# A change to a kernel

A Trainium2 kernel in Tile. Each change is traced through the code before it is run; then its result is given, and at the end why.

## The inputs

From the reference program:

~~~python
D_MODEL = 1024
BATCH = 1
SEQ = 2048
DEPTH = 1
N_META = 16
D_MIX = D_MODEL
GLA_HEADS = 4
GLA_DK = D_MIX // 4 // GLA_HEADS
GLA_DV = D_MIX // 2 // GLA_HEADS
GLA_RANK = 16
GLA_TAU = 16.0
GLA_CHUNK = 64
GLA_PAD = GLA_CHUNK - N_META
SWA_HEADS = 8
SWA_KV_HEADS = 2
SWA_GROUP = SWA_HEADS // SWA_KV_HEADS
SWA_HD = D_MIX // 2 // SWA_HEADS
SWA_WINDOW = 128
SWA_BLOCK = 128
ROPE_DIM = SWA_HD // 4
ROPE_THETA = 500000.0
D_FF = 4 * D_MODEL
EPS = 1e-5
IN_SIZES = (GLA_HEADS * GLA_DK,
            GLA_HEADS * GLA_DK,
            GLA_HEADS * GLA_DV,
            GLA_HEADS * GLA_DV,
            GLA_RANK,
            SWA_HEADS * SWA_HD,
            SWA_KV_HEADS * SWA_HD,
            SWA_KV_HEADS * SWA_HD)
D_IN = sum(IN_SIZES)
kernel_name = "hybrid_gla_swa_sink_meta_layer"
_drawn_inputs = setup_inputs
def setup_inputs(seed: int = 0) -> dict:
    key = jax.random.key(seed)
    ks = jax.random.split(key, 14)
    f32 = jnp.float32
    nrm = lambda k, shape, s: jax.random.normal(k, shape, f32) * s
    return {
        "x": nrm(ks[0], (BATCH, SEQ, D_MODEL), 1.0),
        "meta_tokens": nrm(ks[1], (N_META, D_MODEL), 1.0),
        "norm_mix_w": 1.0 + nrm(ks[2], (DEPTH, D_MODEL), 0.02),
        "w_in": nrm(ks[3], (DEPTH, D_MODEL, D_IN), D_MODEL ** -0.5),
        "w_gate_up": nrm(ks[4], (DEPTH, GLA_RANK, GLA_HEADS * GLA_DK), GLA_RANK ** -0.5),
        "b_gate": nrm(ks[5], (DEPTH, GLA_HEADS * GLA_DK), 0.1),
        "gla_norm_w": 1.0 + nrm(ks[6], (DEPTH, GLA_DV), 0.02),
        "sinks": nrm(ks[7], (DEPTH, SWA_HEADS), 1.0),
        "w_out": nrm(ks[8], (DEPTH, D_MIX, D_MODEL), D_MIX ** -0.5),
        "norm_ff_w": 1.0 + nrm(ks[9], (DEPTH, D_MODEL), 0.02),
        "w_ff1": nrm(ks[10], (DEPTH, D_MODEL, D_FF), D_MODEL ** -0.5),
        "w_ff2": nrm(ks[11], (DEPTH, D_FF, D_MODEL), D_FF ** -0.5),
        "final_norm_w": 1.0 + nrm(ks[12], (D_MODEL,), 0.02),
    }
def setup_inputs(seed=0):
    import zlib
    import numpy as np
    out = dict(_drawn_inputs(seed))
    spreads = {}
    factors = {'norm_mix_w': 3.112,
     'b_gate': 2.82,
     'gla_norm_w': 6.356,
     'sinks': 64.0,
     'norm_ff_w': 10.108,
     'final_norm_w': 8.265}
    for name, (base, spread) in spreads.items():
        noise = np.random.default_rng([zlib.crc32(name.encode()), seed]).standard_normal(out[name].shape)
        drawn = base * np.exp(spread * noise) if base else spread * noise
        out[name] = __import__('jax').numpy.asarray(drawn.astype(out[name].dtype))
    for name, factor in factors.items():
        out[name] = (out[name] * factor).astype(out[name].dtype)
    return out
~~~

## The kernel

This version passes the check below. Parts that the changes do not touch are left out, as marked.

~~~python
import contextlib
import numpy as np
import concourse.bass as bass
import concourse.tile as tile
from concourse import mybir
F32 = mybir.dt.float32
F32R = mybir.dt.float32r
U8 = mybir.dt.uint8
U32 = mybir.dt.uint32
AF = mybir.ActivationFunctionType
ALU = mybir.AluOpType
PSUM = bass.MemoryType.PSUM
DRAM = bass.MemoryType.DRAM
P = 128
D = 1024
L = 2048
KT = 8
NM = 16
NB = 512
TB = L // NB
HALF = 1024
FF = 4096
EPS = 1e-5
VC = 656
VH = 328
LEVELS = (64, 32, 16, 8, 4, 2, 1)
F_SK, F_SQ, F_Q, F_K, F_R = 0, 1, 5, 7, 9
NFEAT = 13
class Layer:
    def __init__(self, tc, a, out):
# ... lines 31 to 40 stand in the diff
        nc.vector.memset(self.eps, EPS)
        self.cp = cp
    def warm_up(self):
        ps = self.px.tile([P, NB], F32, name="warm", tag="sx")
        for _ in range(12):
            self.nc.tensor.matmul(ps[:, :P], lhsT=self.ones, rhs=self.ones, start=True, stop=True)
    def more_consts(self):
        nc, a, cp = self.nc, self.a, self.cp
        t = cp.tile([P, 576], F32, name="tabs", tag="tabs")
        nc.sync.dma_start(out=t, in_=a["tabs"])
        self.ident, self.smask = t[:, 0:P], t[:, P:544]
        self.csm = t[:, 544:576].rearrange("p (a n) -> p a n", a=2)
        wide = self.np_.tile([P, len(LEVELS), 64], U32, name="lwide", tag="sq", bufs=3)
# ... lines 54 to 60 stand in the diff
    def rsqrt(self, pool, src, n, scale, out, parts=P):
        nc = self.nc
        y = pool.tile([P, NB], F32, name="ny", tag="sq", bufs=3)[:parts, :n]
        t = pool.tile([P, NB], F32, name="nt", tag="sq", bufs=3)[:parts, :n]
        nc.scalar.activation(y, src, AF.Ln, bias=self.eps[:parts], scale=scale)
        nc.scalar.activation(y, y, AF.Exp, scale=-0.5)
        nc.vector.scalar_tensor_tensor(t, src, EPS / scale, y, ALU.add, ALU.mult)
        nc.vector.scalar_tensor_tensor(t, t, -0.5 * scale, y, ALU.mult, ALU.mult)
        nc.vector.scalar_tensor_tensor(out, t, 1.5, y, ALU.add, ALU.mult)
    def sumsq_add(self, src, acc, kt, n=NB, parts=P, fast=False):
        nc = self.nc
        if kt == 0:
            nc.scalar.activation(acc, src, AF.Square)
            return
        s = self.np_.tile([P, NB], F32, name="sq", tag="sq", bufs=3)[:parts, :n]
        nc.scalar.activation(s, src, AF.Square)
        (nc.vector if fast else nc.gpsimd).tensor_tensor(acc, acc, s, ALU.add)
    def rstd_bc(self, acc, n=NB, last=None):
        nc = self.nc
        ps = self.px.tile([P, NB], F32, name="psn", tag="sx")[:, :n]
        nc.tensor.matmul(ps, lhsT=self.ones, rhs=acc, start=True, stop=last is None)
        if last is not None:
            nc.tensor.matmul(ps, lhsT=self.ones, rhs=last, start=False, stop=True)
# ... lines 84 to 88 left out
    def rstd_tok(self, accs, n, out):
# ... lines 90 to 92 left out
        for j, acc in enumerate(accs):
            nc.tensor.matmul(ps[:, j : j + 1], lhsT=acc, rhs=self.ones[:, :1], start=True, stop=True)
        self.rsqrt(self.np_, ps, m, 1.0 / D, out, parts=n)
    def split_w(self, src, n=1024):
        nc, wp = self.nc, self.wp
        raw = wp.tile([P, 1024], F32, name="raw", tag="raw")[:, :n]
        nc.sync.dma_start(out=raw, in_=src)
        wh = wp.tile([P, 1024], F32R, name="wh", tag="wh")[:, :n]
        wl = wp.tile([P, 1024], F32R, name="wl", tag="wl")[:, :n]
        nc.scalar.activation(wh, raw, AF.Copy)
        nc.vector.tensor_tensor(wl, raw, wh.bitcast(F32), ALU.subtract)
# ... lines 104 to 120 left out
    def split_scaled(self, src, w, hl):
        nc = self.nc
        h, l = hl
        nc.scalar.activation(h, src, AF.Copy, scale=w)
        nc.vector.scalar_tensor_tensor(l, src, w, h.bitcast(F32), ALU.mult, ALU.subtract)
    def mm3(self, ps, wh, wl, ah, al, first, last, skip=False):
        nc = self.nc
        nc.tensor.matmul(ps, lhsT=wh, rhs=ah, start=first, stop=False, skip_group_check=skip)
        nc.tensor.matmul(ps, lhsT=wl, rhs=ah, start=False, stop=False, skip_group_check=skip)
        nc.tensor.matmul(ps, lhsT=wh, rhs=al, start=False, stop=last, skip_group_check=skip)
    def product(self, w, act, nk=KT, k0=0, n=NB):
        wh, wl = w
        ps = self.pd.tile([P, NB], F32, name="psd", tag="d")[:, :n]
        for k in range(nk):
            c = slice((k0 + k) * P, (k0 + k + 1) * P)
            self.mm3(ps, wh[:, c], wl[:, c], *act(k), k == 0, k == nk - 1)
            if k % 4 == 3 and k != nk - 1:
                yield
        return ps
    def meta_prep(self, cp):
        nc = self.nc
# ... lines 142 to 148 stand in the diff
        for kt in range(KT):
            t = cp.tile([P, 48], F32R, name=f"um{kt}", tag=f"um{kt}")
            nc.vector.tensor_scalar(t, self.ones[:, :48], 0.0, None, ALU.mult)
            self.split_scaled(xm[:, kt, :], self.nmix[:, kt : kt + 1], (t[:, 0:NM], t[:, 32:48]))
            self.sumsq_add(xm[:, kt, :], self.macc, kt, NM)
            self.um.append(t)
    def meta_norm(self, cp):
        nc = self.nc
        self.rbm = cp.tile([P, NM], F32, name="rbm", tag="rbm")
        nc.vector.tensor_copy(self.rbm, self.rstd_bc(self.macc, NM))
        self.rtm = cp.tile([NM, 1], F32, name="rtm", tag="rtm")
        self.rstd_tok([self.macc], NM, self.rtm)
    def rope(self, sp, raw, cs, n):
        nc = self.nc
        sw = sp.tile([P, NB], F32, name="sw", tag="sw", bufs=1)[:, :n]
        nc.vector.stream_shuffle(sw, raw, [(q + 8) % 16 if q < 16 else q for q in range(32)])
        nc.gpsimd.tensor_tensor(sw, sw, cs[:, 1, :], ALU.mult)
        nc.vector.tensor_tensor(raw, raw, cs[:, 0, :], ALU.mult)
        nc.vector.tensor_tensor(raw, raw, sw, ALU.add)
    def in_prep(self, blk, between=()):
# ... lines 169 to 171 left out
        for kt in range(0, KT, 2):
# ... lines 173 to 183 left out
    def in_proj(self, hf, sp):
# ... lines 185 to 192 left out
        def evac(f, nb, ps):
            st = sp.tile([P, NB], F32, name="st", tag="st", bufs=3)
            if F_Q <= f < F_K:
                nc.vector.scalar_tensor_tensor(st, ps, 0.125, rb[nb], ALU.mult, ALU.mult)
            else:
                nc.vector.tensor_tensor(st, ps, rb[nb], ALU.mult)
            if f < F_Q:
                self.rope(sp, st, cs[nb], NB)
            nc.sync.dma_start(out=self.feat[2 * hf + nb, :, f, :], in_=st)
        def meta_features(f, w):
            wh, wl = w
            ps = self.pd.tile([P, NB], F32, name="psd", tag="d")[:, :48]
            for kt in range(KT):
                c = slice(kt * P, (kt + 1) * P)
                nc.tensor.matmul(ps, lhsT=wh[:, c], rhs=self.um[kt], start=kt == 0, stop=False)
                nc.tensor.matmul(ps, lhsT=wl[:, c], rhs=self.um[kt], start=False, stop=kt == KT - 1)
            dst = self.m_sk if f == F_SK else self.m_k[:, f - F_K, :]
            nc.vector.tensor_copy(dst, ps[:, 32:48])
            nc.vector.tensor_tensor(dst, dst, ps[:, 0:NM], ALU.add)
            nc.vector.tensor_tensor(dst, dst, self.rbm, ALU.mult)
            if f == F_SK:
                self.rope(sp, dst, self.csm, NM)
        def features(f):
            w = weights(f)
            for nb in range(2):
                ps = yield from self.product(w, lambda k: u[nb][k])
# ... lines 219 to 223 left out
        def values(ch):
# ... lines 225 to 227 left out
            if hf == 0:
                ps = self.pd.tile([P, NB], F32, name="psd", tag="d")[:48, :VH]
                for kt in range(KT):
                    wh, wl = (t[:, (kt % 3) * VH : (kt % 3 + 1) * VH] for t in ws[kt // 3])
                    nc.tensor.matmul(ps, lhsT=self.um[kt], rhs=wh, start=kt == 0, stop=False)
                    nc.tensor.matmul(ps, lhsT=self.um[kt], rhs=wl, start=False, stop=kt == KT - 1)
                mv = self.m_v[:, ch * VH : (ch + 1) * VH]
                nc.scalar.activation(mv, ps[32:48], AF.Copy)
                nc.vector.tensor_tensor(mv, mv, ps[:NM], ALU.add)
                nc.vector.tensor_scalar(mv, mv, self.rtm, None, ALU.mult)
            for j0 in range(0, 8, 2):
                pss = [self.pd.tile([P, NB], F32, name="psd", tag="d")[:, :VH] for _ in range(2)]
                for k0, k1 in ((0, 3), (3, 6), (6, 8)):
                    for j, ps in zip((j0, j0 + 1), pss):
                        c = slice((j % 4) * P, (j % 4 + 1) * P)
                        for kt in range(k0, k1):
# ... lines 244 to 247 left out
                            nc.tensor.matmul(ps, lhsT=al, rhs=wh, start=False, stop=kt == KT - 1)
                    if k0 == 3:
                        yield
                for j, ps in zip((j0, j0 + 1), pss):
                    st = sp.tile([P, NB], F32, name="st", tag="st", bufs=3)[:, :VH]
                    nc.scalar.activation(st, ps, AF.Copy, scale=rt[:, j : j + 1])
# ... lines 254 to 263 left out
        for i, f in enumerate(first):
            pss.append((yield from self.product(ws[i], lambda k: u[0][k])))
# ... lines 266 to 271 left out
        if hf == 0:
            self.meta_prep(sp)
        for nb in range(2):
            t = sp.tile([P, 2, NB], F32, name="cs", tag="cs", bufs=2)
            nc.sync.dma_start(out=t, in_=a["cs"][2 * hf + nb])
            cs.append(t)
        for i, f in enumerate(first):
            ps = yield from self.product(ws[i], lambda k: u[1][k])
            if i == 0:
                rb.append(self.rstd_bc(accs[1]))
                rt = sp.tile([P, 8], F32, name="rt", tag="rt", bufs=2)
                self.rstd_tok([accs[j // 4][:, (j % 4) * P : (j % 4 + 1) * P] for j in range(8)], P, rt)
                if hf == 0:
                    self.meta_norm(sp)
            evac(f, 1, ps)
            if hf == 0 and f >= F_K:
                meta_features(f, ws[i])
            yield
        yield from features(F_K + 1)
        yield from values(0)
        yield from values(1)
        for f in range(F_SK, F_Q):
            yield from features(f)
        self.have_s = 8 * hf + 8
        for f in range(F_R, last[0]):
            yield from features(f)
        ws = [weights(f) for f in last]
        for nb in range(2):
            for i, f in enumerate(last):
                ps = yield from self.product(ws[i], lambda k: u[nb][k])
                evac(f, nb, ps)
                yield
        self.have_r = 8 * hf + 8
# ... lines 305 to 320 stand in the diff
        a, b = src[lo], src[up]
        nc.scalar.activation(kr[lo, 0, cols], a, AF.Copy)
        nc.scalar.activation(kr[up, 2, cols], b, AF.Copy)
        nc.scalar.activation(kr[up, 1, cols], a, AF.Copy)
        nc.scalar.activation(kr[lo, 3, cols], b, AF.Copy)
        h0 = kr[lo, 0, cols].bitcast(F32)
        h1 = kr[up, 2, cols].bitcast(F32)
        nc.vector.tensor_tensor(kr[lo, 1, cols], a, h0, ALU.subtract)
# ... lines 329 to 343 stand in the diff
        ft = sp.tile([P, 5, P], F32, name="ft", tag="ft")
        nc.sync.dma_start(out=ft, in_=self.feat[blk, :, F_SK:F_Q, j * P : (j + 1) * P])
        vr = sp.tile([P, P], F32, name="vr", tag="vr", bufs=2)
        nc.sync.dma_start(out=vr, in_=self.vals[b, :, 528:656])
        return ft, vr
    def swa_prep(self, b, sp, ld, vprev):
        nc = self.nc
        ft, vr = ld
        cur = 0 if b % 2 else P + NM
        self.split_keys(ft[:, 0, :], slice(cur, cur + P))
        qs = sp.tile([P, 8, P], F32R, name="qs", tag="qs")
        lo, up = slice(0, 64), slice(64, P)
        q = ft[:, 1:5, :]
        nc.scalar.activation(qs[lo, 0:4, :], q[lo], AF.Copy)
        nc.scalar.activation(qs[up, 4:8, :], q[up], AF.Copy)
        nc.vector.tensor_tensor(qs[up, 0:4, :], q[lo], qs[lo, 0:4, :].bitcast(F32), ALU.subtract)
        nc.vector.tensor_tensor(qs[lo, 4:8, :], q[up], qs[up, 4:8, :].bitcast(F32), ALU.subtract)
        vc = sp.tile([P, 2, P], F32R, name="vc", tag="vc", bufs=3)
        self.split_vals(vr, vc)
        vd = None
        if b:
            nc.vector.tensor_tensor(vprev, vr, vprev, ALU.subtract)
            vd = sp.tile([P, 2, P], F32R, name="vd", tag="vd", bufs=2)
            self.split_vals(vprev, vd)
        return qs, vc, vd
    def swa(self, sp):
# ... lines 370 to 376 stand in the diff
        vp, prev = None, None
        nxt = self.swa_prep(0, sp, ld, None)
        for b in range(nblk):
            qs, vc, vd = nxt
            vr = ld[1]
            if b + 1 < nblk:
                while self.have_s <= b + 1:
                    yield
                ld = self.swa_load(b + 1, sp)
            yield
            win = slice(P, 272) if b == 0 else slice(0, 272)
            off = P + NM if b % 2 == 0 else 0
            mask = self.smask[:, off + win.start : off + win.stop]
            oT = sp.tile([P, 4, P], F32, name="oT", tag="oT")
            lhs = [vc] if b == 0 else [prev, vd]
            pk = []
            for kv in range(2):
                pk.append((yield from self.swa_scores(kv, sp, qs, win, mask)))
            for kv in range(2):
                yield from self.swa_values(kv, sp, pk[kv], lhs, oT)
                if kv == 0 and b + 1 < nblk:
                    nxt = self.swa_prep(b + 1, sp, ld, vr)
            nc.sync.dma_start(out=self.mix[b // 4, :, 4:8, (b % 4) * P : (b % 4 + 1) * P], in_=oT)
            self.done_s = b + 1
            prev = vc
    def swa_scores(self, kv, sp, qs, win, mask):
        nc = self.nc
        w = win.stop - win.start
        p = sp.tile([P, 4, 272], F32, name="p", tag="p", bufs=2)
        st = sp.tile([P, 6, 4], F32, name="sst", tag="sst", bufs=2)
        m, nm, es, sm, rs = (st[:, i, :] for i in range(5))
        for g in range(4):
            ps = self.px.tile([P, NB], F32, name="sc", tag="sx")[:, :w]
            qh = qs[:, 4 * kv + g, :]
            nc.tensor.matmul(ps, lhsT=qh, rhs=self.kr[:, 2 * kv, win], start=True, stop=False)
            nc.tensor.matmul(ps, lhsT=qh, rhs=self.kr[:, 2 * kv + 1, win], start=False, stop=True)
            nc.vector.tensor_tensor_reduce(p[:, g, win], ps, mask, 0.125, -1e30, ALU.add, ALU.max, m[:, g : g + 1])
            if g % 2:
                yield
        hs = slice(4 * kv, 4 * kv + 4)
        nc.vector.scalar_tensor_tensor(nm, m, -1.0, self.nsink[:, hs], ALU.mult, ALU.min)
        nc.vector.tensor_tensor(es, self.sinks[:, hs], nm, ALU.add)
        nc.scalar.activation(es, es, AF.Exp)
        for g in range(4):
            nc.scalar.activation(
                p[:, g, win], p[:, g, win], AF.Exp, bias=nm[:, g : g + 1], accum_out=sm[:, g : g + 1]
            )
        nc.vector.tensor_tensor(rs, sm, es, ALU.add)
        nc.vector.reciprocal(rs, rs)
        if win.start == 0:
            nc.vector.tensor_tensor(p[:, :, 0:P], p[:, :, 0:P], p[:, :, P + NM : 272], ALU.add)
        c = slice(win.start, win.start + P + NM)
        for g in range(4):
            nc.gpsimd.tensor_scalar(p[:, g, c], p[:, g, c], rs[:, g : g + 1], 1.0, ALU.mult, ALU.mult)
        return p
# ... lines 432 to 441 stand in the diff
            nc.tensor.transpose(pt[:, g * P : (g + 1) * P], p[:, g, c0 : c0 + P], self.ident)
        ph = sp.tile([P, NB], F32R, name="ph", tag="ph")
        pl = sp.tile([P, NB], F32R, name="pl", tag="pl")
        nc.scalar.activation(ph, pt, AF.Copy)
        nc.vector.tensor_tensor(pl, pt, ph.bitcast(F32), ALU.subtract)
# ... lines 447 to 453 stand in the diff
                    tv = t.rearrange("p (a b) -> p a b", a=4)
                    nc.gpsimd.affine_select(
                        tv, tv, pattern=[[0, 4], [1, P]], compare_op=ALU.is_ge, fill=0.0, base=0, channel_multiplier=-1
                    )
                yield
                yield
                yield
            for t in (ph, pl):
                nc.tensor.matmul(pv, lhsT=v[:, kv, :], rhs=t, start=False, stop=i == len(lhs) - 1 and t is pl)
        ol = sp.tile([64, NB], F32, name="ol", tag="pl")
        nc.scalar.activation(ol, pv[64:P, :], AF.Copy)
        nc.vector.tensor_tensor(
            oT[64 * kv : 64 * kv + 64].rearrange("p a b -> p (a b)"), pv[0:64, :], ol, ALU.add
        )
        yield
    def log_sigmoid(self, z, out):
        nc = self.nc
        nc.scalar.activation(out, z, AF.Abs)
        nc.scalar.activation(out, out, AF.Exp, scale=-1.0)
        nc.scalar.activation(out, out, AF.Ln, bias=1.0)
        nc.vector.scalar_tensor_tensor(out, z, 0.0, out, ALU.min, ALU.subtract)
    def gla_setup(self, cp):
        nc = self.nc
        self.S = cp.tile([P, 2, 2, P], F32, name="S", tag="S")
# ... lines 478 to 484 stand in the diff
    def gates(self, gp, lr, n):
        nc = self.nc
        ps = self.gpsum("lr")
        nc.tensor.transpose(ps[:16, :n], lr, self.ident[:n, :n])
        nc.vector.tensor_copy(self.lrT[0:16, :n], ps[:16, :n])
        yield
        ps = self.gpsum("z")
        for hp in range(2):
            nc.tensor.matmul(
                ps[:, hp * n : (hp + 1) * n], lhsT=self.wg[:, hp * P : (hp + 1) * P], rhs=self.lrT[:, :n],
                start=True, stop=True,
            )
        B = gp.tile([P, 2 * P], F32, name="B", tag="B")[:, : 2 * n]
        g = gp.tile([P, 2 * P], F32, name="g", tag="g", bufs=1)[:, : 2 * n]
        self.log_sigmoid(ps[:, : 2 * n], g)
        for c in (slice(0, n), slice(n, 2 * n)):
            nc.vector.tensor_tensor_scan(B[:, c], self.ones[:, :n], g[:, c], 0.0, ALU.mult, ALU.add)
        return B.rearrange("p (a n) -> p a n", a=2)
    def decayed_keys(self, gp, B, k, n):
        nc = self.nc
        kt = gp.tile([P, 2, P], F32, name="kt", tag="kl", bufs=2)[:, :, :n]
        nc.gpsimd.tensor_tensor(kt, B[:, :, n - 1 : n].to_broadcast([P, 2, n]), B, ALU.subtract)
        nc.scalar.activation(kt, kt, AF.Exp, scale=1.0 / 16.0)
        nc.vector.tensor_tensor(kt, kt, k, ALU.mult)
        return kt
    def transpose_keys(self, gp, kt, n):
        nc = self.nc
        ps = self.gpsum("kT")
        for hp in range(2):
            nc.tensor.transpose(ps[:n, hp * P : (hp + 1) * P], kt[:, hp, :], self.ident)
        kT = gp.tile([P, 2 * P], F32, name="kT", tag="kT")[:n]
        nc.scalar.activation(kT, ps[:n, : 2 * P], AF.Copy)
        return kT
    def outer(self, kT, v, n):
        nc = self.nc
        ps = self.gpsum("kv")
# ... lines 521 to 533 left out
    def gla(self, gp):
# ... lines 535 to 538 left out
        B = yield from self.gates(gp, self.m_v[:, 512:528], NM)
        kt = self.decayed_keys(gp, B, self.m_k, NM)
        yield
        kT = self.transpose_keys(gp, kt, NM)
        yield
        ps = self.outer(kT, self.m_v, NM)
        for hp in range(2):
            for h in range(2):
                r = slice(64 * h, 64 * h + 64)
# ... lines 548 to 550 left out
        for b in range(nblk):
# ... lines 552 to 556 left out
            yield from self.gla_chunk(b, gp, qk, v)
            self.done_g = b + 1
    def gla_level(self, li, gp, B, k):
# ... lines 560 to 565 left out
        c = Bv[:, :, 0, s - 1 : s].to_broadcast([P, 2 * nb, s])
        E = gp.tile([P, 2, P], F32, name="E", tag="E", bufs=2)
        Ev = view(E)
        nc.gpsimd.tensor_tensor(Ev[:, :, 0, :], c, Bv[:, :, 0, :], ALU.subtract)
        nc.gpsimd.tensor_tensor(Ev[:, :, 1, :], Bv[:, :, 1, :], c, ALU.subtract)
        nc.scalar.activation(E, E, AF.Exp, scale=1.0 / 16.0)
        kl = gp.tile([P, 2, P], F32, name="kl", tag="kl", bufs=2)
        nc.gpsimd.tensor_tensor(kl, k, E, ALU.mult)
        ql = gp.tile([P, 2, 2, 64], F32, name="ql", tag="ql", bufs=2)
        qv = self.qpad.rearrange("p h a (n two s) -> p h (a n) two s", two=2, s=s)
        er = Ev[:, :, 1, :].unsqueeze(1).to_broadcast([P, 2, 2 * nb, s])
        nc.vector.tensor_tensor(
            ql.rearrange("p h a (n s) -> p h (a n) s", s=s), qv[:, :, :, 1, :], er, ALU.mult
        )
        return kl, ql
    def gla_level_mm(self, li, AT, kl, ql):
# ... lines 582 to 590 left out
        nc.vector.copy_predicated(
            av[:, :, :, 1, :], mk.unsqueeze(1).to_broadcast([P, 4, 64 // s, s]),
            ps[:, :256].rearrange("p (h n s) -> p h n s", h=4, s=s),
        )
    def gla_chunk(self, b, gp, qk, v):
        nc = self.nc
        cols = slice((b % 4) * P, (b % 4 + 1) * P)
        q, k = qk[:, 0:2, :], qk[:, 2:4, :]
        B = yield from self.gates(gp, v[:, 512:528], P)
# ... lines 600 to 602 left out
        nc.gpsimd.tensor_tensor(qkp, q, k, ALU.mult)
        yield
        ps = self.gpsum("dg")
        for hp in range(2):
            nc.tensor.matmul(ps[:, 2 * hp : 2 * hp + 2], lhsT=qkp[:, hp, :], rhs=self.hsel, start=True, stop=True)
# ... lines 608 to 610 left out
        for h in range(4):
            nc.gpsimd.tensor_scalar(AT[:, h, :], self.ident, dg[:, h : h + 1], 1.0, ALU.mult, ALU.mult)
# ... lines 613 to 621 left out
        nc.scalar.activation(eB, B, AF.Exp, scale=1.0 / 16.0)
        qB = gp.tile([P, 2, P], F32, name="qB", tag="qB", bufs=1)
        nc.gpsimd.tensor_tensor(qB, q, eB, ALU.mult)
# ... lines 625 to 629 left out
        for h in range(4):
            c = slice(h * P, (h + 1) * P)
# ... lines 632 to 639 left out
        nc.vector.tensor_scalar(vv, st[:, 0, :], 1.0 / P, EPS, ALU.mult, ALU.add)
        nc.scalar.activation(y, vv, AF.Ln)
        nc.scalar.activation(y, y, AF.Exp, scale=-0.5)
        nc.vector.tensor_tensor(t, y, y, ALU.mult)
        nc.vector.scalar_tensor_tensor(t, t, -0.5, vv, ALU.mult, ALU.mult)
        nc.vector.scalar_tensor_tensor(st[:, 1, :], t, 1.5, y, ALU.add, ALU.mult)
        nc.vector.tensor_tensor(
            o, po.rearrange("p (h c) -> p h c", h=4), st[:, 1, :].unsqueeze(2).to_broadcast([P, 4, P]), ALU.mult
# ... lines 648 to 650 left out
        for hp in range(2):
            for h in range(2):
                rr = slice(64 * h, 64 * h + 64)
                c = hp * 256 + h * P
                nc.vector.scalar_tensor_tensor(
                    self.S[rr, hp, h, :], self.S[rr, hp, h, :], eB[rr, hp, P - 1 : P], ps[rr, c : c + P],
                    ALU.mult, ALU.add,
# ... lines 658 to 666 left out
        nc.gpsimd.tensor_tensor(sg, sg, rf, ALU.mult)
        yield
        pt = self.gpsum("oT")
        for h in range(4):
            nc.tensor.transpose(pt[:, h * P : (h + 1) * P], o[:, h, :], self.ident)
        mo = gp.tile([P, 4, P], F32, name="mo", tag="o", bufs=1)
        nc.vector.scalar_tensor_tensor(mo.rearrange("p a b -> p (a b)"), pt, self.gn, sg, ALU.mult, ALU.mult)
        nc.sync.dma_start(out=self.mix[b // 4, :, 0:4, cols], in_=mo)
    def load_mix(self, blks, mx, pool=None):
        nc = self.nc
        for i, blk in enumerate(blks):
            self.need_mix(4 * blk + 4)
            mx.append([])
            for kt in range(0, KT, 2):
# ... lines 681 to 683 left out
                for k in range(2):
                    h, l = self.pair("m", F32R, pool)
                    tk = t[:, k * NB : (k + 1) * NB]
                    nc.scalar.activation(h, tk, AF.Copy)
                    nc.vector.tensor_tensor(l, tk, h.bitcast(F32), ALU.subtract)
# ... lines 689 to 693 left out
    def out_proj(self, blk, mx, halloc, acc, after=None):
        nc, a = self.nc, self.a
        hs = []
        for m in range(KT):
# ... lines 698 to 700 left out
            ps = yield from self.product(w, lambda k: mx[k])
# ... lines 702 to 706 left out
            hs.append(h)
# ... lines 708 to 710 left out
        return hs
    def acc_tile(self):
        return self.np_.tile([P, NB], F32, name="acc", tag="acc", bufs=2)
    def trunk(self, blk, ahead_of, hid_pair, last):
# ... lines 715 to 721 left out
        hs = yield from self.out_proj(blk, mx[0], self.halves("h", F32, units), accs[0])
        f = []
        for m in range(KT):
            f.append(self.pair("f"))
            self.split_scaled(hs[m], self.nff[:, m : m + 1], f[m])
        rb = []
        hid = [[None] * 4 for _ in range(8)]
        def up(ff):
            w = self.split_w(a["w1"][ff].rearrange("p k c -> p (k c)"))
            ps = yield from self.product(w, lambda k: f[k])
# ... lines 732 to 734 left out
            nc.vector.scalar_tensor_tensor(r, ps, 0.0, rb[0], ALU.max, ALU.mult)
            nc.scalar.activation(r, r, AF.Square)
            h, l = hid_pair(ff)
            nc.scalar.activation(h, r, AF.Copy)
            nc.vector.tensor_tensor(l, r, h.bitcast(F32), ALU.subtract)
            hid[ff // 4][ff % 4] = (h, l)
            yield
        def final(acc):
            rf = self.rstd_bc(acc)
            for m in range(KT):
                h = hs[m]
                nc.vector.scalar_tensor_tensor(h, h, self.nfin[:, m : m + 1], rf, ALU.mult, ALU.mult)
                nc.sync.dma_start(out=self.out[blk, :, m, :], in_=h)
        def down(g):
            if g == 7:
                accs[0] = self.acc_tile()
            for mp in range(4):
                w = self.split_w(a["w2"][g, mp].rearrange("p m k c -> p (m k c)"))
                for mi in range(2):
                    m = 2 * mp + mi
                    ps = yield from self.product(w, lambda k: hid[g][k], 4, 4 * mi)
                    nc.vector.tensor_tensor(hs[m], hs[m], ps, ALU.add)
                    if g == 7:
                        self.sumsq_add(hs[m], accs[0], m)
# ... lines 759 to 763 left out
        yield from up(0)
        for g in range(8):
            for t in range(1, 4):
                yield from up(4 * g + t)
            if g < 7:
                yield from up(4 * g + 4)
# ... lines 770 to 772 left out
            yield from down(g)
        def finish():
            final(accs[0])
        if last:
            self.left = hs, units, hid[6], hid[7]
        else:
            self.finish = finish
    def tail_pair(self, blks, ax, hb, pq):
# ... lines 781 to 786 left out
        lo_half, up_half = slice(0, NB), slice(NB, 1024)
# ... lines 788 to 792 left out
        def op_hi(n, src):
            h, l = self.unit("oh", F32R, spots[n].pop(0)), self.unit("ol", F32R, spots[n].pop(0))
            nc.scalar.activation(h, src, AF.Copy)
            for c in (lo_half, up_half):
                ops[n].append((h[:, c], l[:, c]))
            return lambda: nc.vector.tensor_tensor(l, src, h.bitcast(F32), ALU.subtract)
        def normed(t, j):
            nc.vector.tensor_tensor(two(t), two(t), rb[j].unsqueeze(1).to_broadcast([P, 2, NB]), ALU.mult)
        def scale(m, h):
            nc.scalar.activation(h, h, AF.Copy, scale=self.nff[:, m : m + 1])
        def after(j):
            done = []
            def then(m, h):
                nc.sync.dma_start(out=self.hres[j, :, m, :], in_=h)
                done.append((m, h))
                if m:
                    scale(*done[m - 1])
                if m == KT - 1:
                    scale(m, h)
# ... lines 812 to 827 left out
        for j in range(2):
            yield from self.out_proj(blks[j], mx[j], self.halves("h", F32, hu[j]), accs[j], after(j))
# ... lines 830 to 833 left out
        def w_hi(src):
            wh = self.wp.tile([P, 1024], F32R, name="wh", tag="wh")
            wl = self.wp.tile([P, 1024], F32R, name="wl", tag="wl")
            nc.scalar.activation(wh, src, AF.Copy)
            return (wh, wl), lambda: nc.vector.tensor_tensor(wl, src, wh.bitcast(F32), ALU.subtract)
# ... lines 839 to 850 left out
    ):
        nc, a = self.nc, self.a
        hs1, units1, hid6, hid7 = self.left
        lo_half, up_half = slice(0, NB), slice(NB, 1024)
        TT = nc.vector.tensor_tensor
        W = {}
# ... lines 857 to 866 left out
        def sums(j):
            r0, r1 = W[j]["r0"], W[j]["r1"]
            x = W[j]["x"] = raw_tile("x")
            TT(x[:, up_half], r0[:, lo_half], r1[:, lo_half], ALU.subtract)
            TT(r1[:, lo_half], r1[:, lo_half], r1[:, up_half], ALU.add)
            TT(x[:, lo_half], r1[:, lo_half], r0[:, lo_half], ALU.subtract)
# ... lines 873 to 878 left out
        def sum_d(j):
            r0 = W[j]["r0"]
            TT(r0[:, up_half], r0[:, up_half], W[j]["x"][:, lo_half], ALU.subtract)
        def hi_d(j):
            src = W[j]["r0"][:, up_half]
            h, l = self.pair("s4")
            nc.scalar.activation(h, src, AF.Copy)
            W[j][3] = h, l
            W[j]["lo_d"] = lambda: TT(l, src, h.bitcast(F32), ALU.subtract)
        lows = {}
        def hi(n, u, src):
            lows[n, u] = op_hi(n, src)
        b11, b21, b12, b22 = hu[0][:2], hu[0][2:], hu[1][:2], hu[1][2:]
        t1 = [None, None]
        def sum_1(u):
            t1[u] = self.unit("t1", F32, ax)
            TT(t1[u], b12[u], b11[u], ALU.subtract)
        def sum_2(u):
            TT(b11[u], b22[u], t1[u], ALU.subtract)
            hi(6, u, b11[u])
        def sum_3(u):
            TT(b12[u], b22[u], b12[u], ALU.subtract)
        def sum_4(u):
            TT(b21[u], b21[u], b11[u], ALU.subtract)
        add_up = lambda: (sums(0), sum_d(0))
        now = 0
        chain = [
# ... lines 906 to 920 left out
            (0, 0, lambda: hi(5, 0, t1[0])),
            (1.23, 0, lambda: sum_3(0)),
            (1.23, 6, lambda: W[0]["lo_b"]()),
            (0, 0, lambda: hi(5, 1, t1[1])),
# ... lines 925 to 928 left out
            (0, 0, lambda: hi(7, 0, b12[0])),
            (1.23, 5, lambda: W[0]["lo_c"]()),
            (0, 0, lambda: hi(7, 1, b12[1])),
# ... lines 932 to 936 left out
            (0, 0, lambda: hi(4, 0, b21[0])),
            (0.69, 8, lambda: W[0]["lo_d"]()),
            (0, 0, lambda: hi(4, 1, b21[1])),
# ... lines 940 to 962 left out
        for i in range(16):
# ... lines 964 to 972 left out
            for k, (h, l) in enumerate((hid6, hid7)[g]):
                c = slice((i % 2) * NB + k * P, (i % 2) * NB + (k + 1) * P)
                self.mm3(ps, wh[:, c], wl[:, c], h, l, k == 0, k == 3)
            if i == 1:
                psn = self.px.tile([P, NB], F32, name="psn", tag="sx")
                nc.tensor.matmul(psn, lhsT=self.ones, rhs=accs[1], start=True, stop=True)
# ... lines 979 to 997 left out
        def f_scale(u, i):
            h = f_state[u][:, i * NB : (i + 1) * NB]
            m = 2 * u + i
            nc.vector.scalar_tensor_tensor(h, h, self.nfin[:, m : m + 1], f_state["rf"], ALU.mult, ALU.mult)
# ... lines 1002 to 1010 left out
        def pair_product(ps, w, n, first):
            wh, wl = w
            for k, (h, l) in enumerate(ops[n]):
                c = slice(k * P, (k + 1) * P)
# ... lines 1015 to 1021 left out
        plan = (("", "0", "", "1", "aA", "s", "bBc"), ("0", "1", "a", "A", "s", "bB", "c"))
# ... lines 1023 to 1032 left out
        def close_1(o):
            o["t5"], o["t3"] = self.pair("t53", F32)
            TT(o["t5"], o["c00"], o["u2"], ALU.subtract)
            TT(o["t3"], o["c11"], o["u2"], ALU.subtract)
        def close_2(o):
            TT(o["u2"], o["c11"], o["t5"], ALU.add)
            o["t4"], _ = self.pair("t4", F32)
            TT(o["t4"], o["s"], o["u2"], ALU.subtract)
        W2 = self.second(blks, ax, hb, pq, w_hi, two)
        for j in range(16):
# ... lines 1043 to 1045 left out
            for slot, (n, b) in enumerate(((1, "b0"), (6, "b1"), (2, "b0"), (5, "b2"), (7, "b1"), (4, "b3"), (3, "b2"))):
# ... lines 1047 to 1071 left out
                elif slot == 1:
# ... lines 1073 to 1077 left out
                    nc.scalar.activation(o["s"], o["b0"], AF.Copy)
# ... lines 1079 to 1093 left out
                if "A" in todo:
# ... lines 1095 to 1116 left out
        hs, hid, ws, rest = W2.run()
        for _ in self.last_down(blks, hs, hid, ws, rest):
# ... lines 1119 to 1121 left out
    def last_down(self, blks, hs, hid, ws, rest):
        nc = self.nc
        def final(nb, c, acc, last):
# ... lines 1125 to 1127 left out
            for m in range(KT):
                h = hs[nb][m][:, c]
# ... lines 1130 to 1132 left out
                eng.tensor_tensor(o[:, m % k, :], h, rf, ALU.mult)
# ... lines 1134 to 1137 left out
        for nb, c in [(0, slice(0, NB)), (1, slice(0, 256)), (1, slice(256, NB))]:
# ... lines 1139 to 1141 left out
            def weigh(m):
                h = hs[nb][m][:, c]
                nc.scalar.activation(h, h, AF.Copy, scale=self.nfin[:, m : m + 1])
            for m in range(KT):
                ps = yield from self.product(ws[m], lambda k: tuple(t[:, c] for t in hid[k][nb]), 4, 0, n)
# ... lines 1147 to 1150 left out
                h = hs[nb][m][:, c]
                nc.vector.tensor_tensor(h, h, ps, ALU.add)
                if m == KT - 1 and tail:
# ... lines 1154 to 1165 left out
            weigh(KT - 2)
            weigh(KT - 1)
# ... lines 1168 to 1181 left out
    def run(self):
# ... lines 1183 to 1190 left out
        with (
            tc.tile_pool(name="scratch", bufs=1, space=DRAM) as dr,
            tc.tile_pool(name="const", bufs=1) as cp,
            tc.tile_pool(name="norm", bufs=1) as self.np_,
            tc.tile_pool(name="wts", bufs=3) as self.wp,
            tc.tile_pool(name="acts", bufs=16) as self.ap_,
            contextlib.ExitStack() as rest,
            tc.tile_pool(name="pd", bufs=3, space=PSUM) as self.pd,
            tc.tile_pool(name="px", bufs=2, space=PSUM) as self.px,
        ):
            self.feat = dr.tile([TB, P, NFEAT, NB], F32, name="feat", tag="feat")
            self.vals = dr.tile([L // P, P, VC], F32, name="vals", tag="vals")
            self.mix = dr.tile([TB, P, KT, NB], F32, name="mix", tag="mix")
            self.hres = dr.tile([2, P, KT, NB], F32, name="hres", tag="hres")
# ... lines 1205 to 1207 left out
            self.consts(cp)
            self.warm_up()
            with (
                tc.tile_pool(name="pm", bufs=1, space=PSUM) as self.pm,
                tc.tile_pool(name="mixc", bufs=1) as mc,
                tc.tile_pool(name="swa", bufs=1) as sp,
                tc.tile_pool(name="gla", bufs=1) as gp,
            ):
                self.swa_setup(mc)
                self.gla_setup(mc)
                self.streams = [self.gla(gp), self.swa(sp)]
                with tc.tile_pool(name="sa", bufs=1) as sa:
# ... lines 1220 to 1234 left out
            with (
                tc.tile_pool(name="ax", bufs=16) as ax,
                tc.tile_pool(name="pq", bufs=3, space=PSUM) as pq,
# ... lines 1238 to 1240 left out
class Second:
    AHEAD = 2
    ORDER = (
# ... lines 1244 to 1246 left out
        (4, 3, True, "e", ALU.subtract),
        (6, 2, False, "f", ALU.add),
        (2, 1, False, "f", ALU.subtract),
# ... lines 1250 to 1297 left out
    def load_r(self, kp, quad):
        t = self.R[kp, quad] = self.lay.unit("rw", F32, self.ax)
        src = self.a["w2q"][2 * kp : 2 * kp + 2, :, quad * NB : (quad + 1) * NB]
        self.nc.sync.dma_start(out=self.two(t), in_=src.rearrange("k p c -> p k c"))
# ... lines 1302 to 1305 left out
    def load_acc(self, name, j, odd):
        self.acc[name] = []
        for u in range(2):
            t = self.lay.unit("acc", F32)
            src = self.lay.hres[j].rearrange("p (q two) c -> p two q c", two=2)[:, odd, 2 * u : 2 * u + 2, :]
            self.nc.sync.dma_start(out=self.two(t), in_=src)
# ... lines 1312 to 1318 left out
    def split(self, src):
        nc = self.nc
        h, l = self.lay.unit("h", F32R, self.ax), self.lay.unit("l", F32R, self.ax)
        nc.scalar.activation(h, src, AF.Copy)
        nc.vector.tensor_tensor(l, src, h.bitcast(F32), ALU.subtract)
        return [(h[:, c], l[:, c]) for c in (slice(0, NB), slice(NB, 1024))]
# ... lines 1325 to 1333 left out
    def sum_3(self, kp):
        self.combine(kp, 2, 0, 2, ALU.subtract)
    def sum_2(self, kp):
        self.combine(kp, 0, 3, 0, ALU.subtract)
    def sum_4(self, kp):
        self.combine(kp, 1, 1, 0, ALU.subtract)
    def sum_acc(self, out, x, y, u):
        self.nc.vector.tensor_tensor(self.acc[out][u], self.acc[x][u], self.acc[y][u], ALU.subtract)
    def prepare(self, s):
        st = self.steps[s]
        nc = self.nc
        src = self.B[s]
        self.w[s], w_lo = self.w_hi(self.R[st["kp"], st["quad"]])
        h, l = self.lay.unit("bh", F32R, self.hb), self.lay.unit("bl", F32R)
        nc.scalar.activation(h, src, AF.Copy)
        self.b[s] = [(h[:, c], l[:, c]) for c in (slice(0, NB), slice(NB, 1024))]
        w_lo()
        nc.vector.tensor_tensor(l, src, h.bitcast(F32), ALU.subtract)
# ... lines 1352 to 1357 left out
    def run(self):
# ... lines 1359 to 1366 left out
        for s, st in enumerate(self.steps):
# ... lines 1368 to 1373 left out
            for half in range(2):
                for m in range(4):
                    c = slice(half * NB + m * P, half * NB + (m + 1) * P)
# ... lines 1377 to 1384 left out
        hs = [[None] * KT for _ in range(2)]
        for mp in range(4):
            hs[0][2 * mp], hs[0][2 * mp + 1] = tiles["c11"][mp], tiles["c21"][mp]
            hs[1][2 * mp], hs[1][2 * mp + 1] = tiles["f"][mp], tiles["e"][mp]
        rest = [lambda: evict(*read)]
        for u in range(2):
            rest.append(lambda u=u: nc.vector.tensor_tensor(acc["e"][u], acc["e"][u], acc["c21"][u], ALU.add))
            rest.append(lambda u=u: nc.vector.tensor_tensor(acc["f"][u], acc["e"][u], acc["f"][u], ALU.subtract))
        return hs, self.hid, self.ws, rest
def rope_tables(pos):
    inv = (1.0 / (np.float32(500000.0) ** (np.arange(0, 16, 2, dtype=np.float32) / np.float32(16)))).astype(np.float32)
    ang = (pos.astype(np.float32)[None, :] * inv[:, None]).astype(np.float32)
    c = np.ones((64, pos.size), np.float32)
    s = np.zeros((64, pos.size), np.float32)
    c[0:8] = c[8:16] = np.cos(ang)
    s[0:8] = -np.sin(ang)
    s[8:16] = np.sin(ang)
    return np.stack([np.tile(c, (2, 1)), np.tile(s, (2, 1))], axis=1)
def layout(inp):
    f = {k: np.asarray(v) for k, v in inp.items()}
    A = {}
    A["x"] = f["x"][0].T.reshape(KT, P, TB, NB).transpose(2, 1, 0, 3)
    A["meta"] = f["meta_tokens"].T.reshape(KT, P, NM).transpose(1, 0, 2)
    vecs = [f[n].reshape(KT, P).T for n in ("norm_mix_w", "norm_ff_w", "final_norm_w")]
    w = f["w_in"][0]
    sq = [np.concatenate([np.arange(64) + 1552 + 64 * t, np.arange(64) + 1552 + 64 * (4 + t)]) for t in range(4)]
    cols = [np.arange(2064, 2192)] + sq + [np.arange(P) + c for c in (0, 128, 256, 384, 1024, 1152, 1280, 1408)]
    A["wf"] = np.stack([w[:, c].reshape(KT, P, P).transpose(1, 0, 2) for c in cols])
    vc = np.concatenate([np.arange(512, 1024), np.arange(1536, 1552), np.arange(2192, 2320)])
    A["wv"] = w[:, vc].reshape(KT, P, 2, VH).transpose(2, 1, 0, 3)
    rows = np.concatenate([np.arange(512)] + [c - 1552 + 512 for c in sq])
    A["wo"] = f["w_out"][0][rows].reshape(KT, P, KT, P).transpose(2, 1, 0, 3)
# ... lines 1417 to 1423 stand in the diff
    neg = np.float32(-1e30)
    pv = np.where(j > i, np.float32(0), neg)
    cu = np.where(j <= i, np.float32(0), neg)
    mt = np.zeros((P, NM), np.float32)
    tabs = [np.eye(P, dtype=np.float32), cu, mt, pv, mt, cu, rope_tables(np.arange(NM)).reshape(P, 2 * NM)]
    A["tabs"] = np.concatenate(tabs, axis=1)
    lm = np.zeros((P, len(LEVELS), 64), np.uint32)
    jj = np.arange(P)
    for n, s in enumerate(LEVELS):
        for c in range(64):
            blk = c // s
            lm[:, n, c] = (jj // (2 * s) == blk) & (jj % (2 * s) < s)
    A["lmask"] = lm
# ... lines 1437 to 1443 stand in the diff
    from concourse.bass_utils import run_bass_kernel_spmd
    A = layout(inputs)
    nc = bacc.Bacc("TRN2", target_bir_lowering=False, num_devices=1)
    aps = {k: nc.dram_tensor(k, v.shape, mybir.dt.from_np(v.dtype), kind="ExternalInput").ap() for k, v in A.items()}
    out = nc.dram_tensor("out", (TB, P, KT, NB), F32, kind="ExternalOutput").ap()
    with tile.TileContext(nc) as tc:
        Layer(tc, aps, out).run()
    res = run_bass_kernel_spmd(nc, [A], core_ids=[0]).results[0]["out"]
    return np.ascontiguousarray(
        np.asarray(res).transpose(0, 3, 2, 1).reshape(1, L, D)
    )
~~~

## The check

Each version is built for the chip and then run in the instruction-level simulator with its race detector on. The run must end, and the outputs must be finite and agree with the reference within bounds. A version can fail by a data race, a semaphore race, a deadlock, NaN or inf, wrong values, a read of memory that it has not written, or a refusal by the build. The simulator fills memory that was never written with NaN and refuses most reads of bytes that still belong to an earlier tile. Tile gives a tile its slot at its first write; tiles of one tag take their slots in the order in which the code first writes them, while other ready work may be reordered; a deadlock over slots is found when the kernel is built.

## Change 1, to the kernel above

~~~diff
--- before.py
+++ after.py
@@ -31,10 +31,10 @@
         self.tc, self.nc, self.a, self.out = tc, tc.nc, a, out
     def consts(self, cp):
         nc, a = self.nc, self.a
-        t = cp.tile([P, 35], F32, name="vecs", tag="vecs")
+        t = cp.tile([P, 39], F32, name="vecs", tag="vecs")
         nc.sync.dma_start(out=t, in_=a["vecs"])
         self.nmix, self.nff, self.nfin = t[:, 0:8], t[:, 8:16], t[:, 16:24]
-        self.sinks, self.hsel, self.gn = t[:, 24:32], t[:, 32:34], t[:, 34:35]
+        self.sinks, self.hsel, self.gn, self.hmask = t[:, 24:32], t[:, 32:34], t[:, 34:35], t[:, 35:39]
         self.ones = cp.tile([P, P], F32, name="ones", tag="ones")
         nc.vector.memset(self.ones, 1.0)
         self.eps = cp.tile([P, 57], F32, name="eps", tag="eps")[:, 0:1]
@@ -54,7 +54,7 @@
         nc.sync.dma_start(out=wide, in_=a["lmask"])
         self.lmask = cp.tile([P, len(LEVELS), 64], U8, name="lmask", tag="lmask")
         nc.vector.tensor_copy(self.lmask, wide)
-        self.wg = cp.tile([17, 256], F32, name="wg", tag="wg")
+        self.wg = cp.tile([P, 256], F32, name="wg", tag="wg")
         nc.sync.dma_start(out=self.wg, in_=a["wg"])
         self.nsink = cp.tile([P, 8], F32, name="nsink", tag="nsink")
         nc.vector.tensor_scalar(self.nsink, self.sinks, -1.0, None, ALU.mult)
@@ -142,7 +142,7 @@
         self.m_sk = cp.tile([P, NM], F32, name="m_sk", tag="m_sk")
         self.m_k = cp.tile([P, 2, NM], F32, name="m_k", tag="m_k")
         self.m_v = cp.tile([NM, VC], F32, name="m_v", tag="m_v")
-        xm = cp.tile([P, KT, NM], F32, name="xm", tag="xm")
+        xm = cp.tile([P, NB], F32, name="xm", tag="sw", bufs=1)[:, : KT * NM].rearrange("p (k n) -> p k n", k=KT)
         nc.sync.dma_start(out=xm, in_=self.a["meta"])
         self.macc = cp.tile([P, NM], F32, name="macc", tag="macc")
         self.um = []
@@ -305,16 +305,15 @@
     def swa_setup(self, cp):
         nc = self.nc
         self.kr = cp.tile([P, 4, 272], F32R, name="kr", tag="kr")
-        self.vm = cp.tile([64, 2, P], F32R, name="vm", tag="vm")
-        self.ptm = cp.tile([64, NB], F32R, name="ptm", tag="ptm")
-        for c in range(4):
-            nc.vector.tensor_scalar(self.ptm[:, c * P : (c + 1) * P], self.ones[:64], 0.0, None, ALU.mult)
-        for c in range(2):
-            nc.vector.tensor_scalar(self.vm[:, c, :], self.ones[:64], 0.0, None, ALU.mult)
-    def swa_meta(self):
+        self.vm = cp.tile([P, 2, P], F32R, name="vm", tag="vm")
+        self.ptm = cp.tile([P, NB], F32R, name="ptm", tag="ptm")
+        self.pm4 = cp.tile([P, P], F32R, name="pm4", tag="pm4")
+    def swa_meta(self, sp):
         self.split_keys(self.m_sk, slice(P, P + NM))
-        for r in (0, 32):
-            self.split_vals(self.m_v[:, 528:656], self.vm[r : r + NM], shift=r)
+        t = sp.tile([P, P], F32, name="vr", tag="vr", bufs=2)
+        for r in range(0, P, NM):
+            self.nc.sync.dma_start(out=t[r : r + NM], in_=self.m_v[:, 528:656])
+        self.split_vals(t, self.vm)
     def split_keys(self, src, cols):
         nc, kr = self.nc, self.kr
         lo, up = slice(0, 64), slice(64, P)
@@ -329,15 +328,11 @@
         nc.vector.tensor_tensor(kr[up, 3, cols], b, h1, ALU.subtract)
         nc.vector.tensor_tensor(kr[up, 0, cols], a, h0, ALU.subtract)
         nc.vector.tensor_tensor(kr[lo, 2, cols], b, h1, ALU.subtract)
-    def split_vals(self, src, dst, shift=0):
+    def split_vals(self, src, dst):
         nc = self.nc
         s = src.rearrange("p (a b) -> p a b", a=2)
         nc.scalar.activation(dst[:, :, 0:64], s, AF.Copy)
-        if shift:
-            hi = self.vm[0:NM, :, 0:64].bitcast(F32)
-        else:
-            hi = dst[:, :, 0:64].bitcast(F32)
-        nc.vector.tensor_tensor(dst[:, :, 64:128], s, hi, ALU.subtract)
+        nc.vector.tensor_tensor(dst[:, :, 64:128], s, dst[:, :, 0:64].bitcast(F32), ALU.subtract)
     def swa_load(self, b, sp):
         nc = self.nc
         blk, j = b // 4, b % 4
@@ -370,7 +365,7 @@
         nc = self.nc
         while not (self.have_s and self.have_v):
             yield
-        self.swa_meta()
+        self.swa_meta(sp)
         nblk = L // P
         ld = self.swa_load(0, sp)
         yield
@@ -432,10 +427,15 @@
     def swa_values(self, kv, sp, p, lhs, oT):
         nc = self.nc
         pt = self.px.tile([P, NB], F32, name="trm", tag="sx")
+        nc.tensor.transpose(pt[0:64, 0:P], p[:, :, P : P + NM], self.ident)
+        nc.scalar.activation(self.pm4[0:64], pt[0:64, 0:P], AF.Copy)
+        nc.vector.tensor_tensor(self.pm4[64:P], pt[0:64, 0:P], self.pm4[0:64].bitcast(F32), ALU.subtract)
         for g in range(4):
-            nc.tensor.transpose(pt[:NM, g * P : (g + 1) * P], p[:, g, P : P + NM], self.ident)
-        nc.scalar.activation(self.ptm[0:NM, :], pt[:NM], AF.Copy)
-        nc.vector.tensor_tensor(self.ptm[32 : 32 + NM, :], pt[:NM], self.ptm[0:NM, :].bitcast(F32), ALU.subtract)
+            d, s = self.ptm[:, g * P : (g + 1) * P], self.pm4.bitcast(F32)
+            if g < 2:
+                nc.scalar.activation(d, s, AF.Copy, scale=self.hmask[:, g : g + 1])
+            else:
+                nc.gpsimd.tensor_scalar(d, s, self.hmask[:, g : g + 1], 1.0, ALU.mult, ALU.mult)
         pt = self.px.tile([P, NB], F32, name="tr", tag="sx")
         c0 = 0 if len(lhs) == 2 else P + NM
         for g in range(4):
@@ -447,7 +447,7 @@
         yield
         yield
         pv = self.pm.tile([P, NB], F32, name="pv", tag="pv", bufs=1)
-        nc.tensor.matmul(pv, lhsT=self.vm[:48, kv, :], rhs=self.ptm[:48, :], start=True, stop=False)
+        nc.tensor.matmul(pv, lhsT=self.vm[:, kv, :], rhs=self.ptm, start=True, stop=False)
         for i, v in enumerate(lhs):
             if i:
                 for t in (ph, pl):
@@ -478,7 +478,7 @@
         nc.gpsimd.memset(self.S, 0.0)
         self.qpad = cp.tile([P, 2, 2, P], F32, name="qpad", tag="qpad")
         nc.gpsimd.memset(self.qpad, 0.0)
-        self.lrT = cp.tile([17, P], F32, name="lrT", tag="lrT")
+        self.lrT = cp.tile([P, P], F32, name="lrT", tag="lrT")
         nc.vector.memset(self.lrT, 1.0)
     def gpsum(self, name):
         return self.pm.tile([P, NB], F32, name=name, tag="gl", bufs=2)
@@ -1417,7 +1417,7 @@
     A["w1"] = f["w_ff1"][0].reshape(KT, P, 32, P).transpose(2, 1, 0, 3)
     A["w2"] = f["w_ff2"][0].reshape(8, 4, P, 4, 2, P).transpose(0, 3, 2, 4, 1, 5)
     A["w2q"] = f["w_ff2"][0].reshape(16, 2, P, 4, 2, P).transpose(0, 2, 4, 1, 3, 5).reshape(16, P, 2048)
-    A["wg"] = np.concatenate([f["w_gate_up"][0], f["b_gate"]], axis=0)
+    A["wg"] = np.concatenate([f["w_gate_up"][0], f["b_gate"], np.zeros((P - 17, 256), np.float32)], axis=0)
     pos = np.arange(L) + NM
     A["cs"] = rope_tables(pos).reshape(P, 2, TB, NB).transpose(2, 0, 1, 3)
     i, j = np.arange(P)[:, None], np.arange(P)[None, :]
@@ -1437,7 +1437,8 @@
     hs = np.zeros((P, 2), np.float32)
     hs[:64, 0] = 1
     hs[64:, 1] = 1
-    A["vecs"] = np.concatenate(vecs + [np.broadcast_to(f["sinks"][0], (P, 8)), hs, f["gla_norm_w"][0][:, None]], axis=1)
+    hm = (np.arange(P)[:, None] % 64 // NM == np.arange(4)[None, :]).astype(np.float32)
+    A["vecs"] = np.concatenate(vecs + [np.broadcast_to(f["sinks"][0], (P, 8)), hs, f["gla_norm_w"][0][:, None], hm], axis=1)
     return {k: np.ascontiguousarray(v) for k, v in A.items()}
 def kernel(**inputs):
     import concourse.bacc as bacc
~~~

### Trace

1. The hunks, in order.
 - consts: `vecs` grows from 35 to 39 columns; `self.hmask` = columns 35:39.
 - more_consts: `wg` goes from 17 to 128 partitions.
 - meta_prep: `xm` moves from its own tag to tag `sw`, bufs=1, as a view of a [P, NB] tile.
 - swa_setup and swa_meta: `vm` and `ptm` go to 128 partitions; `pm4` [128,128] F32R is new; the zero fills are removed; `swa_meta` takes `sp`, fills a `vr` tile with eight DMAs and splits it.
 - split_vals: the shift is removed.
 - swa: the call becomes `swa_meta(sp)`.
 - swa_values: one 64-column transpose, a split into `pm4`, four masked copies into `ptm`, and a K=128 matmul.
 - gla_setup: `lrT` goes to 128 partitions.
 - layout: `wg` is padded with zero rows; `vecs` gains `hm`.

2. Does `vecs` line up? Three vectors of 8 make 24, sinks 8 make 32, `hs` 2 makes 34, the norm 1 makes 35, and `hm` 4 makes 39. The tile is `[P, 39]`, loaded whole. `np.arange(P)[:, None] % 64 // NM` evaluates left to right, so p=0 gives 0, p=37 gives 2, p=127 gives 63//16 = 3. Compared with arange(4) this is [128,4]. The slices match.

3. Is the padded gate matmul correct? `wg` has 16 + 1 + 111 = 128 rows, 256 columns. `nc.vector.memset(self.lrT, 1.0)` writes all 128 rows; `self.lrT[0:16, :n]` is then overwritten. Row 16 is one against `b_gate`; rows 17 to 127 contribute 1.0 × 0.0. Every row read has been written, for n=16 and for n=128. The value is unchanged.

4. Can `xm` in tag `sw` deadlock? `xm` is first written by its DMA in `meta_prep(sp)`, and its readers are `split_scaled` and `sumsq_add` in that same function. None of these needs a later `sw` tile; their outputs are `um`, `macc` and `sq` tiles. The other user, `rope`, is reached through `evac` with `cs[nb]`, and `cs.append(t)` is printed after `meta_prep`. So with one slot, `xm` comes first, then the rope tiles, each waiting on completed reads. The slot is freed by work that needs nothing behind it.

5. Is the view right? `[:, : KT * NM]` is 128 columns, rearranged to k=8, n=16, matching `A["meta"]` of (P, KT, NM). The shape [P, NB] and bufs=1 equal rope's own request. All of `xm` is written before it is read.

6. Space: `pm4` adds 512 bytes per partition to `mixc`, while the separate `xm` saved 8×16×4 = 512 bytes in the pool of `in_proj`. The vecs row grows by 16 bytes. `vm`, `ptm`, `wg` and `lrT` keep their bytes per partition, since fewer partitions reserve the same bytes on all. The total cannot be formed from the printed lines; the growth is small.

7. Does `vm` get every byte? r runs 0, 16, ..., 112: eight DMAs of `self.m_v[:, 528:656]`, 16×128, into `t[r : r + NM]`. They cover 128 partitions of 128 columns. DMA may start at partition 16; the compute instructions then start at partition 0. `split_vals(t, self.vm)` writes columns 0:64 and 64:128 of both heads on all partitions. The removed zero fill is therefore not needed. `m_v` is read after `while not (self.have_s and self.have_v)`; the line that sets `have_v` is left out, but the earlier version read the same columns at the same place, and Tile tracks the dependency on `m_v`'s writers.

8. Can tag `vr` with bufs=2 jam? First writes: `t`, then block 0's vr, then block 1's vr. Block 1's takes the slot of `t`, whose last readers are the two instructions of `split_vals`, waiting only on the eight DMAs. Block 2's takes block 0's slot, whose last use is `vprev` in `swa_prep(1, ...)`, traced before the load of block 2 in trip b=1. The last trip loads nothing. The order holds.

9. Is the transpose legal and in place? `p[:, :, P : P + NM]` is [128, 4, 16] with steps 272 and 1; the output `pt[0:64, 0:P]` is [64,128]. The partition comes from dim 0 alone and later dims are free steps, which the Trainium skill's SBUF page allows for an operand. Row 16g+n holds head g, meta token n. One bank is used, 512 bytes of it. Whether the builder's transpose insists on a two-dimensional input is not shown in any printed line; this stays the largest unknown.

10. Are the columns of `p` final before the transpose? For b=0, win is 128:272 and `c` is 128:272. For b>0, `c` is 0:144, covering 128:144. Both hold the scaled meta weights, finite and written for all four g.

11. Does the split into `pm4` work? ScalarE writes `pm4[0:64]`; VectorE reads `pt[0:64]` and `pm4[0:64]`, both starting in quadrant 0, and writes `pm4[64:P]`. Only one input is in PSUM. Output at partition 64 from inputs at 0 has 64 partitions, the same form as `qs[up, 0:4, :]` from `q[lo]`. All 128 rows of `pm4` are written before the masked copies read them.

12. What lands in `ptm`? For g=0, rows 0:16 hold the high part and 64:80 the low part, other rows 0. For g=2, rows 32:48 and 96:112; for g=3, 48:64 and 112:128. Each g fills 128 columns and all partitions, so 512 columns are covered. Multiplying by 1.0 or 0.0 keeps rounded values exact, and `pm4` is finite, so no 0 × NaN arises.

13. Are these engines legal? ScalarE takes a [128,1] scale. GpSimd reads SBUF `pm4` and `hmask` and writes SBUF; no PSUM operand is involved. The F32R output is a dtype of the same width, already rounded by the write to `pm4`.

14. Does the matmul give the old sum? `vm[:, kv, :]` repeats the 16 meta rows every 16 partitions. For column block g the nonzero rows give Σ v[n]·(high + low), just what rows 0:16 and 32:48 gave before. `start=True` opens the bank and the later matmuls accumulate. Output [128,512] is one bank.

15. Reuse of `pm4` and `ptm` between kv=0 and kv=1: both are single persistent tiles. ACT's next write of `pm4` must follow the Pool and ACT reads, and `ptm`'s next writes must follow the matmul. Tile records these WAR edges on tile accesses and emits the semaphores; nothing is hand-ordered.

16. Weighing: no step found a wrong index, an unwritten byte, or a slot cycle. The riskiest access is the 64-column strided transpose, closed on layout by `pt[0:64, 0:P]` matching 4×16 columns; a refusal of its three-dimensional operand, or a few hundred bytes of space in an unseen later pool, would be the likeliest failure. A pass is forecast.

Verdict before the run: it passes the check (chance of passing: 86 in 100).

### Result

The version was refused by the build.

~~~text
AssertionError: matmul: the stationary operand (lhsT) lowers to [[1088, 128], [272, 4], [1, 16]], which must be a [K, M] pattern with exactly one free dimension (got 3 dims including the partition dim); slice or rearrange lhsT so its free dims merge (the compiler back end: "RHS AP can only have one free dimension")
  line 1172, in drive: self.mix_stage()
  line 1177, in mix_stage: if next(s, self) is self:
  line 391, in swa: yield from self.swa_values(kv, sp, pk[kv], lhs, oT)
  line 430, in swa_values: nc.tensor.transpose(pt[0:64, 0:P], p[:, :, P : P + NM], self.ident)
~~~

## Trying a fix

Step 9 found this fault: it left open whether the builder accepts a three-dimensional transpose input. The message answers: `p[:, :, P : P + NM]` lowers to [272, 4] and [1, 16], which cannot merge, since 272 is not 16. A repair must supply 64 adjacent columns.

~~~diff
--- before.py
+++ after.py
@@ -428,5 +428,7 @@
         nc = self.nc
         pt = self.px.tile([P, NB], F32, name="trm", tag="sx")
-        nc.tensor.transpose(pt[0:64, 0:P], p[:, :, P : P + NM], self.ident)
+        pc = sp.tile([P, NB], F32, name="pc", tag="pl")[:, : 4 * NM]
+        nc.vector.tensor_copy(pc.rearrange("p (a b) -> p a b", a=4), p[:, :, P : P + NM])
+        nc.tensor.transpose(pt[0:64, 0:P], pc, self.ident)
         nc.scalar.activation(self.pm4[0:64], pt[0:64, 0:P], AF.Copy)
         nc.vector.tensor_tensor(self.pm4[64:P], pt[0:64, 0:P], self.pm4[0:64].bitcast(F32), ALU.subtract)
~~~

`pc` is 64 adjacent columns, so the transpose input has one free dimension, and row 16g+n still holds head g, token n. Tag `pl` adds no space; its order becomes `pc`, `pl`, `ol`, and the transpose releases `pc` without needing `pl`. What the refusal may have hidden remains: the space for `pm4`, and GpSimd writing F32R into `ptm`. Both look acceptable, so a pass is likelier than not. Chance of passing: 85 in 100.

The patched version passed the check.

The run confirms that the packed copy `pc` cures the fault for the check, and that the GpSimd writes into `ptm` and the space for `pm4` pass; the patched version was not run on a chip. "A repair must supply 64 adjacent columns" is too strict: one uniform step suffices. Given up: with one `pl` slot, `pc` waits for the last read of the previous `ol`. The scaling in `swa_scores` could instead write the meta columns into a packed tile, with an instruction of their own for each head.

## Why change 1 failed

Outside DoubleRow, the build requires the free dims of a stationary operand to merge into one, a limit that its message takes from the compiler back end. It applies to a transpose because, by the Trainium skill's TensorE page, that is a matmul which computes `in.T @ identity`; a matmul computes `lhsT.T @ rhs`, so the data stands as the stationary operand. Before the change, `p[:, g, P : P + NM]` took one head per transpose, so there was a single free dim.

On a chip. The build refuses this version, so no program exists and nothing reaches a chip.

The trace in hindsight. Step 9 went wrong. It wrote down the operand's shape and steps correctly, then accepted them because "later dims are free steps", citing the SBUF page. That rule tells where a later dim is addressed; it does not settle how many free dims a stationary operand may have. The step called the builder's demand "the largest unknown" and step 16 named this refusal among the likeliest failures, yet the forecast was a pass.

The printed code gave a warning: the removed `p[:, g, P : P + NM]` and other printed transposes, such as `p[:, g, c0 : c0 + P]`, `kt[:, hp, :]` and `o[:, h, :]`, each pass one free dim.

Step 4 names `evac` alone as the way to `rope`. `meta_features` calls it too, for `F_SK`, but it reads `self.um`, which `meta_prep` builds, so `xm` still comes first in tag `sw`.

Step 16's other candidate, space in a later pool, is not what the message reports, and the patched version fits. Steps 11 to 14, on the split, the masked copies and the wider matmul, hold in the run of the patched version.

To carry over. When a change alters the slice that a TensorE transpose or matmul takes as its stationary operand, write out its [step, count] list and check that its free dims merge into one. Two free dims, each with a count above one, merge only where the outer step equals the inner step times the inner count.
